# A change to a kernel

A Trainium2 kernel in Tile for eight cores. Each change is traced through the code before it is run; then its result is given, and at the end why.

## The inputs

From the reference program:

~~~python
D_MODEL = 1024
BATCH = 1
SEQ = 1024
DEPTH = 1
CHUNK = 64
HEAD_DIM = 64
POOL_WINDOWS = (2, 4, 8, 16)
POOL_WIDTH = D_MODEL // 4
POOL_GROUP = POOL_WIDTH // len(POOL_WINDOWS)
DSA_WIDTH = 3 * D_MODEL // 8
DSA_HEADS = DSA_WIDTH // HEAD_DIM
FOX_WIDTH = 3 * D_MODEL // 8
FOX_HEADS = FOX_WIDTH // HEAD_DIM
MIX_WIDTH = POOL_WIDTH + DSA_WIDTH + FOX_WIDTH
IDX_HEADS = 8
IDX_DIM = 32
DSA_TOPK_MAX = 256
DSA_QBLOCK = 32
FOX_QBLOCK = 128
RMS_EPS = 1e-6
IN_SIZES = (
    POOL_WIDTH, POOL_WIDTH,
    DSA_WIDTH, DSA_WIDTH, DSA_WIDTH, DSA_WIDTH,
    IDX_HEADS * IDX_DIM, IDX_DIM, IDX_HEADS,
    FOX_WIDTH, FOX_WIDTH, FOX_WIDTH, FOX_WIDTH,
    FOX_HEADS,
)
IN_COLS = 2 * POOL_WIDTH + 4 * DSA_WIDTH + IDX_HEADS * IDX_DIM + IDX_DIM + IDX_HEADS + 4 * FOX_WIDTH + FOX_HEADS
kernel_name = 'hybrid_pool_dsa_fox_chunk_causal'
_drawn_inputs = setup_float32
def setup_float32(seed: int = 0) -> dict:
    key = jax.random.key(0)
    ks = jax.random.split(key, 9)
    x = jax.random.normal(ks[0], (BATCH, SEQ, D_MODEL), jnp.float32)
    w_in = jax.random.normal(ks[1], (DEPTH, D_MODEL, IN_COLS), jnp.float32) * D_MODEL ** -0.5
    norm_g = 1.0 + 0.02 * jax.random.normal(ks[2], (DEPTH, D_MODEL), jnp.float32)
    pool_w = jax.random.normal(ks[3], (DEPTH, len(POOL_WINDOWS), POOL_GROUP, POOL_GROUP), jnp.float32) * POOL_GROUP ** -0.5
    pool_scale = 1.0 + 0.1 * jax.random.normal(ks[4], (DEPTH, POOL_WIDTH), jnp.float32)
    fox_bf = 3.0 + 0.5 * jax.random.normal(ks[5], (DEPTH, FOX_HEADS), jnp.float32)
    w_out = jax.random.normal(ks[6], (DEPTH, MIX_WIDTH, D_MODEL), jnp.float32) * MIX_WIDTH ** -0.5
    final_g = 1.0 + 0.02 * jax.random.normal(ks[7], (D_MODEL,), jnp.float32)
    return {'x': x, 'w_in': w_in, 'norm_g': norm_g, 'pool_w': pool_w, 'pool_scale': pool_scale,
            'fox_bf': fox_bf, 'w_out': w_out, 'final_g': final_g}
def setup_float32(seed=0):
    import zlib
    import numpy as np
    out = dict(_drawn_inputs(seed))
    spreads = {}
    factors = {'norm_g': 5.933, 'fox_bf': 4.402, 'final_g': 2.861}
    for name, (base, spread) in spreads.items():
        noise = np.random.default_rng([zlib.crc32(name.encode()), seed]).standard_normal(out[name].shape)
        drawn = base * np.exp(spread * noise) if base else spread * noise
        out[name] = __import__('jax').numpy.asarray(drawn.astype(out[name].dtype))
    for name, factor in factors.items():
        out[name] = (out[name] * factor).astype(out[name].dtype)
    return out
def setup_inputs():
    return {k: jnp.asarray(v).astype(jnp.bfloat16) for k, v in setup_float32(0).items()}
~~~

## The kernel

This version passes the check below.

~~~python
import contextlib
import numpy as np
from concourse import mybir
import concourse.bass as bass
F32 = mybir.dt.float32
F16 = mybir.dt.float16
BF = mybir.dt.bfloat16
ALU = mybir.AluOpType
ACT = mybir.ActivationFunctionType
GROUPS = [list(range(8))]
NITER = 9
NEG = -30000.0
def input_shard_spec():
    return {}
def _consts():
    p = np.arange(128)
    g, i = p // 16, p % 16
    lim = np.zeros((8, 128, 8), np.float32)
    pool = np.zeros((8, 128, 8, 128), np.float16)
    for c in range(8):
        pos = 128 * g + 16 * c + i
        n = (pos // 64 + 1) * 64
        n2 = 128 * (g + 1)
        lim[c, :, 0] = pos
        lim[c, :, 1] = n
        lim[c, :, 2] = 1024.0 / n2
        nn = np.maximum(n, 257).astype(np.float64)
        hi = np.sqrt(np.maximum(n2 - 256, 0) / 256.0) + 0.02
        lo = -np.sqrt(np.maximum(n2 / (nn - 255) - 1, 0)) - 0.02
        lo = np.where(n > 256, lo, -1.0)
        hi = np.where(n > 256, hi, 1.0)
        lim[c, :, 3] = 1 - 1024.0 / n2
        lim[c, :, 4] = -np.log(hi - lo)
        lim[c, :, 5] = -1024.0 / n2
        lim[c, :, 6] = -lo / (hi - lo)
        lim[c, :, 7] = np.where(n > 256, 3e38, -1e29)
        hpos = 128 * g + 16 * ((c + 7) % 8) + i
        for wi, wd in enumerate((2, 4, 8, 16)):
            cnt = np.minimum(pos + 1, wd).astype(np.float64)
            for s in range(2):
                src = pos if s == 0 else hpos
                d = pos[None, :] - src[:, None]
                m = ((d >= 0) & (d < wd) & (src[:, None] >= 0)) / cnt[None, :]
                if s == 1:
                    m = m * (src[:, None] // 16 == pos[None, :] // 16 - 1)
                else:
                    m = m * (src[:, None] // 16 == pos[None, :] // 16) - np.eye(128)
                pool[c, :, s * 4 + wi, :] = m
    cst = np.zeros((128, 408), np.float32)
    q2 = np.arange(128)
    cst[:, 0:128] = np.eye(128)
    cst[:, 128:256] = (q2[:, None] % 16 == (np.arange(128) // 8)[None, :])
    cst[:, 256:384] = (q2[:, None] <= q2[None, :])
    cst[:, 384:392] = (q2[:, None] // 16 == np.arange(8)[None, :])
    cst[:, 392:408] = (q2[:, None] // 8 == np.arange(16)[None, :])
    return lim, pool, cst
def kernel(tc, ins, outs):
    nc = tc.nc
    x, w_in, norm_g, pool_w = ins["x"], ins["w_in"], ins["norm_g"], ins["pool_w"]
    pool_scale, fox_bf, w_out, final_g = ins["pool_scale"], ins["fox_bf"], ins["w_out"], ins["final_g"]
    out = outs[0]
    lim_t, pool_t, cst_t = _consts()
    lim_d = nc.inline_tensor(lim_t, name="limtab")
    pool_d = nc.inline_tensor(pool_t, name="pooltab")
    one_d = nc.inline_tensor(np.ones((1, 6144), np.float16), name="onetab")
    cst_d = nc.inline_tensor(cst_t.astype(mybir.dt.np(BF)), name="csttab")
    pid = nc.sync.partition_id()
    wv = w_in[0].rearrange("(k p) c -> p k c", p=128)
    ENG = mybir.EngineType
    with contextlib.ExitStack() as es:
        sb = es.enter_context(tc.sbuf_pool(name="sb", bufs=1))
        wk = es.enter_context(tc.sbuf_pool(name="wk", bufs=2))
        ps = es.enter_context(tc.psum_pool(name="ps", bufs=2))
        es.enter_context(tc.manual_schedule())
        def T(shape, dt, name, tag=None):
            if tag:
                return sb.tile(shape, dt, name=name, tag=tag)
            return sb.tile(shape, dt, name=name)
        def big():
            return ps.tile([128, 1024], F32, name="big", tag="big", bufs=3)
        def small(shape=(128, 512), dt=F32):
            return ps.tile(list(shape), dt, name="small", tag="small", bufs=2)
        mm = nc.tensor.matmul
        dma = nc.sync.dma_start
        def later(inst, after):
            tc.add_manual_dep(inst.ins, after.ins.name, mybir.DependencyInfo(mybir.DependencyClass.Sync, mybir.DependencyReason.DATA), reason="later")
        def bcast(dst, src, **kw):
            with tc.collective(replica_groups=GROUPS, shared_outs=[dst], sems=1) as cc:
                o = kw.pop("view", dst)
                cc.remote_dma_broadcast_einops(o, src, remote_sem=cc.sems[0], **kw)
                cc.wait_inc(cc.sems[0], 16, acquire=[dst])
        ROWS = dict(repeat="R (g i) f -> S (R i) g f", sizes=dict(i=16))
        cst = T([128, 408], BF, "cst")
        nc.scalar.dma_start(out=cst[:], in_=cst_d[:, :])
        g8 = T([8, 128], BF, "g8")
        nc.scalar.dma_start(out=g8[:], in_=norm_g[0].rearrange("(k p) -> k p", k=8))
        nc.scalar.preload_act_table_set("natural_log_exp_and_others")
        xo = T([128, 1024], BF, "xo")
        dma(out=xo[:], in_=x[0].rearrange("(g c i) d -> c g i d", g=8, c=8)[bass.ds(pid, 1), :, :, :].rearrange("o g i d -> (o g) i d"))
        widx = T([128, 8, 296], BF, "widx", tag="s_e")
        dma(out=widx[:], in_=wv[:, :, 2048:2344])
        lim = T([128, 8], F32, "lim")
        dma(out=lim[:], in_=lim_d[bass.ds(pid, 1), :, :].rearrange("o p t -> (o p) t"))
        bfB = T([128, 6], BF, "bfB")
        dma(out=bfB[:], in_=fox_bf[0:1, :].broadcast_to([128, 6]))
        wff = T([128, 8, 6], BF, "wff")
        dma(out=wff[:], in_=wv[:, :, 3880:3886])
        wk_ = [T([128, 8, 384], BF, "wk%d" % a, tag="t_wk%d" % a) for a in range(2)]
        wv_ = [T([128, 8, 384], BF, "wv%d" % a, tag="t_wv%d" % a) for a in range(2)]
        wq_ = [T([128, 8, 384], BF, "wq%d" % a, tag="t_wq%d" % a) for a in range(2)]
        wg_ = [T([128, 8, 384], BF, "wg%d" % a) for a in range(2)]
        Qa = [T([67, 6, 128], F16, "QaF"), T([65, 6, 128], F16, "QaD")]
        Kg = [T([67, 128, 6, 8], F16, "KgF", tag="t_kg"), T([65, 128, 6, 8], F16, "KgD")]
        Vg = [T([128, 8, 390], F16, "VgF"), T([128, 8, 390], F16, "VgD")]
        dma(out=wk_[0][:], in_=wv[:, :, 2728:3112])
        dma(out=wq_[0][:], in_=wv[:, :, 2344:2728])
        for a in range(2):
            dma(out=Kg[a][64:65].rearrange("o m h g -> o (m h g)"), in_=one_d[:, :])
        dma(out=wv_[0][:], in_=wv[:, :, 3112:3496])
        def const(v, name):
            t = T([128, 1], F32, name)
            nc.vector.memset(t[:], v)
            return t
        eps, tiny, forty, one1 = const(1e-6, "eps"), const(1e-20, "tiny"), const(40.0, "forty"), const(1.0, "one1")
        th = const(0.5, "th")
        L = T([128, 1152], F16, "L")
        nc.gpsimd.memset(L[:].bitcast(F32), 0.0)
        key = T([128, 1024], F32, "key", tag="s_c")
        nc.gpsimd.iota(key[:], pattern=[[1, 1024]], base=0, channel_multiplier=0, allow_small_or_imprecise_dtypes=True)
        key8 = T([128, 8], F32, "key8")
        nc.gpsimd.tensor_copy(key8[:], key[:, 0:8])
        idb = cst[:, 0:128]
        idn = T([128, 128], F16, "idn")
        nc.gpsimd.tensor_copy(idn[:], idb)
        id32 = T([128, 128], F32, "id32")
        nc.gpsimd.tensor_copy(id32[:], idb)
        on32 = T([128, 128], F32, "on32")
        nc.gpsimd.memset(on32[:], 1.0)
        sel = T([128, 24], F32, "sel")
        nc.gpsimd.tensor_copy(sel[:], cst[:, 384:408])
        wrm = T([128, 512], F16, "wrm")
        nc.vector.memset(wrm[:], 0.0)
        psc_ = ps.tile([128, 1024], F32, name="score", tag="big", bufs=3)
        def warm(n):
            for _ in range(n):
                mm(psc_[:, 0:512], wrm[:, 0:128], wrm[:], start=True, stop=True)
        warm(8)
        gT = T([128, 8], F32, "gT")
        pg = small([128, 8], BF)
        nc.tensor.transpose(pg[:], g8[:], cst[0:8, 0:8])
        nc.vector.tensor_copy(gT[:], pg[:])
        px = small([128, 8, 128], BF)
        for k in range(8):
            nc.tensor.transpose(px[:, k, :], xo[:, 128 * k:128 * k + 128], idb)
        xg = T([128, 8, 128], F32, "xg", tag="s_f")
        hb = T([128, 8, 128], BF, "hb")
        lb = T([128, 8, 128], BF, "lb")
        HV = [slice(0, 4), slice(4, 8)]
        for s in HV:
            nc.vector.tensor_tensor(out=xg[:, s, :], in0=px[:, s, :], in1=gT[:, s, None].broadcast_to([128, 4, 128]), op=ALU.mult)
        for s in HV:
            nc.scalar.copy(hb[:, s, :], xg[:, s, :])
            nc.vector.tensor_tensor(out=lb[:, s, :], in0=xg[:, s, :], in1=hb[:, s, :], op=ALU.subtract)
        junkA = T([128, 1024], BF, "junkA")
        def rstd(xt, name):
            ss = T([128, 1], F32, "ss" + name)
            nc.scalar.activation(out=junkA[:], in_=xt, func=ACT.Square, accum_out=ss[:])
            nc.scalar.activation(out=ss[:], in_=ss[:], func=ACT.Ln, scale=1.0 / 1024, bias=eps[:])
            r = T([128, 1], F32, "r" + name)
            nc.scalar.activation(out=r[:], in_=ss[:], func=ACT.Exp, scale=-0.5)
            return r
        ro = rstd(xo[:], "o")
        dg = T([128, 128], F32, "dg")
        nc.gpsimd.tensor_scalar(out=dg[:], in0=id32[:], scalar1=ro[:], scalar2=None, op0=ALU.mult)
        addm = T([128, 1024], F32, "addm")
        nc.vector.tensor_scalar(out=addm[:], in0=key[:], scalar1=lim[:, 1:2], scalar2=-1e30, op0=ALU.is_ge, op1=ALU.mult)
        nc.vector.scalar_tensor_tensor(out=addm[:], in0=key[:], scalar=-1e-6, in1=addm[:], op0=ALU.mult, op1=ALU.add)
        def proj_T(w3, pt=None, ts=range(3)):
            pt = pt or small()
            for t in ts:
                for k in range(8):
                    mm(pt[:, 128 * t:128 * t + 128], w3[:, k, 128 * t:128 * t + 128], hT[:, k, :], start=(k == 0), stop=(k == 7))
            return pt
        def kproj(a, pt=None):
            kT = T([64, 16, 6, 8], F16, "kT%d" % a)
            pt = pt or proj_T(wk_[a])
            v = pt[:, 0:384].rearrange("p (t g i) -> p t g i", t=3, i=16)
            d = kT[:].rearrange("p i (t two) g -> p two t g i", two=2)
            nc.scalar.copy(d[:, 0], v[0:64])
            op = nc.scalar.copy(d[:, 1], v[64:128])
            bcast(Kg[a][0:64], kT[:].rearrange("p i h g -> p (i h g)"), view=Kg[a][0:64].rearrange("p (r i) h g -> p r (i h g)", r=8), repeat="R p f -> S p R f")
            return op
        def vproj(a):
            vo = vos[a]
            pv = small()
            for k in range(8):
                mm(pv[:, 0:384], hT[:, k, :], wv_[a][:, k, :], start=(k == 0), stop=(k == 7))
            op = nc.scalar.copy(vo[:, :, 0:64], pv[:, 0:384].rearrange("p (h d) -> p h d", d=64))
            bcast(Vg[a][:], vo[:].rearrange("p h d -> p (h d)"), **ROWS)
            return op
        def qproj(a):
            pt = proj_T(wq_[a])
            v = pt[:, 0:384].rearrange("p (t q) -> p t q", q=128)
            d = Qa[a][0:64].rearrange("p (t two) q -> p two t q", two=2)
            for j in range(2):
                if a == 0:
                    nc.vector.tensor_scalar(out=d[:, j], in0=v[64 * j:64 * j + 64], scalar1=0.125, scalar2=None, op0=ALU.mult)
                else:
                    nc.scalar.activation(out=d[:, j], in_=v[64 * j:64 * j + 64], func=ACT.Copy, scale=0.125)
        pi = small()
        for k in range(8):
            mm(pi[:, 0:296], hb[:, k, :], widx[:, k, :], start=(k == 0), stop=False)
        for k in range(4):
            mm(pi[:, 0:296], lb[:, k, :], widx[:, k, :], start=False, stop=False)
        prb = small()
        mm(prb[:, 0:128], on32[:], dg[:], start=True, stop=True)
        for k in range(4, 8):
            mm(pi[:, 0:296], lb[:, k, :], widx[:, k, :], start=False, stop=(k == 7))
        warm(4)
        rB = T([128, 128], F32, "rB")
        nc.scalar.copy(rB[:], prb[:, 0:128])
        hT = T([128, 8, 128], F16, "hT")
        for s in HV:
            nc.vector.tensor_tensor(out=hT[:, s, :], in0=xg[:, s, :], in1=rB[:, None, :].broadcast_to([128, 4, 128]), op=ALU.mult)
        zi = T([128, 296], F32, "zi")
        nc.scalar.activation(out=zi[:, 256:296], in_=pi[:, 256:296], func=ACT.Copy, scale=ro[:])
        nc.scalar.activation(out=zi[:, 0:256], in_=pi[:, 0:256], func=ACT.Copy, scale=ro[:])
        k3 = T([128, 96], F16, "k3")
        nc.vector.tensor_copy(k3[:, 0:32], zi[:, 256:288])
        nc.vector.tensor_copy(k3[:, 64:96], zi[:, 256:288])
        nc.vector.tensor_tensor(out=k3[:, 32:64], in0=zi[:, 256:288], in1=k3[:, 0:32], op=ALU.subtract)
        pk = small([96, 128], F16)
        nc.tensor.transpose(pk[:], k3[:], idn[:])
        ptk = proj_T(wk_[0], ts=[0, 1])
        k3T = T([96, 128], F16, "k3T")
        k3op = nc.vector.tensor_copy(k3T[:], pk[:])
        ikg = T([96, 8, 128], F16, "ikg")
        bcast(ikg[:], k3T[:], repeat="R p f -> S p R f")
        iqv = zi[:, 0:256].rearrange("p (h d) -> p h d", h=8)
        q3 = T([128, 8, 96], F16, "q3")
        nc.scalar.copy(q3[:, :, 32:64], iqv)
        nc.vector.tensor_copy(q3[:, :, 0:32], iqv)
        nc.vector.tensor_tensor(out=q3[:, :, 64:96], in0=iqv, in1=q3[:, :, 0:32], op=ALU.subtract)
        A = T([128, 16, 8], F32, "A")
        nc.gpsimd.tensor_tensor(
            out=A[:], in0=cst[:, 128:256].rearrange("p (q h) -> p q h", h=8),
            in1=zi[:, None, 288:296].broadcast_to([128, 16, 8]), op=ALU.mult)
        vos = [T([128, 6, 65], F16, "vo%d" % a) for a in range(2)]
        nc.gpsimd.memset(Qa[0][64:67], -1.0)
        for a in range(2):
            nc.gpsimd.memset(Qa[a][64:65].bitcast(F32), 0.0)
            nc.gpsimd.memset(vos[a][:, :, 64:65], 1.0)
        on16 = T([128, 128], F16, "on16")
        nc.gpsimd.memset(on16[:], 1.0)
        PTs = [T([128, 8, 128], F16, "PT%d" % j) for j in range(3)]
        for t in PTs:
            nc.gpsimd.memset(t[:, 4:8, 0:64], 0.0)
        pq2 = big()
        pq = small([96, 8, 128], F16)
        for h in range(8):
            nc.tensor.transpose(pq[:, h, :], q3[:, h, :], idn[:])
        proj_T(wk_[0], ptk, ts=[2])
        pl = pq2
        mm(pl[:, 0:8], A[:].rearrange("p q h -> p (q h)"), sel[:, 0:8], start=True, stop=True)
        iqT = T([96, 128, 8], F16, "iqT", tag="t_iqT")
        nc.scalar.copy(iqT[:, 64:128, :].rearrange("p q h -> p h q"), pq[:, :, 64:128])
        nc.vector.tensor_copy(iqT[:, 0:64, :].rearrange("p q h -> p h q"), pq[:, :, 0:64])
        iwc = T([128, 8], F32, "iwc")
        nc.vector.tensor_copy(iwc[:], pl[:, 0:8])
        nc.vector.tensor_tensor(
            out=L[:].rearrange("p (g c) -> p g c", c=144)[:, :, 0:16],
            in0=sel[:, None, 8:24].broadcast_to([128, 8, 16]), in1=iwc[:, :, None].broadcast_to([128, 8, 16]), op=ALU.mult)
        later(dma(out=wk_[1][:], in_=wv[:, :, 896:1280]), k3op)
        k0op = kproj(0, ptk)
        pff = small()
        for k in range(8):
            mm(pff[:, 0:6], hT[:, k, :], wff[:, k, :], start=(k == 0), stop=(k == 7))
        warm(3)
        u = T([128, 6], F32, "u")
        nc.vector.tensor_tensor(out=u[:], in0=pff[:, 0:6], in1=bfB[:], op=ALU.add)
        ua = T([128, 6], F32, "ua")
        nc.scalar.activation(out=ua[:], in_=u[:], func=ACT.Abs)
        nc.scalar.activation(out=ua[:], in_=ua[:], func=ACT.Exp, scale=-1.0)
        nc.scalar.activation(out=ua[:], in_=ua[:], func=ACT.Ln, bias=one1[:])
        lf = T([128, 6], F32, "lf")
        lfop = nc.vector.scalar_tensor_tensor(out=lf[:], in0=u[:], scalar=0.0, in1=ua[:], op0=ALU.min, op1=ALU.subtract)
        lc = T([128, 2, 8, 6], F32, "lc")
        lfg = lc[:, 0]
        nc.gpsimd.memset(lc[:, 1, 0, :], 0.0)
        bcast(lfg, lf[:], **ROWS)
        def forget_rows():
            for g in range(1, 8):
                nc.gpsimd.tensor_tensor(out=lc[:, 1, g, :], in0=lc[:, 1, g - 1, :], in1=lc[:, 0, g - 1, :], op=ALU.add)
            l16 = T([128, 2, 2, 48], F16, "l16")
            lcv = lc[:].rearrange("p a g h -> p a (g h)")
            nc.gpsimd.tensor_copy(l16[:, 0], lcv)
            nc.gpsimd.tensor_tensor(out=l16[:, 1], in0=lcv, in1=l16[:, 0], op=ALU.subtract)
            pf = small()
            for j in range(4):
                mm(pf[:, 0:48], (cst[:, 256:384], on16[:])[j // 2], l16[:, j % 2, j // 2, :], start=(j == 0), stop=(j == 3))
            Fc = T([128, 48], F32, "Fc")
            F16t = T([128, 2, 48], F16, "F16t")
            nc.vector.tensor_copy(Fc[:].rearrange("p (h g) -> p h g", h=6), pf[:, 0:48].rearrange("p (g h) -> p h g", h=6))
            nc.vector.tensor_copy(F16t[:, 0, :], Fc[:])
            op = nc.vector.tensor_tensor(out=F16t[:, 1, :], in0=Fc[:], in1=F16t[:, 0, :], op=ALU.subtract)
            for a in range(2):
                dma(out=Kg[0][65 + a:66 + a].rearrange("o m h g -> o m (h g)"), in_=F16t[:, a, :])
            return op
        maskC = T([128, 1024], F16, "maskC")
        def dots(g):
            n = 128 * (g + 1)
            pd = big()
            for h0 in range(0, n, 512):
                m = min(512, n - h0)
                rhs = ikg[:].rearrange("p r (g i) -> p g r i", i=16)[:, h0 // 128:(h0 + m) // 128]
                mm(pd[:, h0:h0 + m], iqT[:, 16 * g:16 * g + 16, :].rearrange("p q h -> p (q h)"), rhs, start=True, stop=True)
            R = wk.tile([128, 1024], F16, name="R", tag="R", bufs=3)
            if g % 2 == 1:
                nc.scalar.activation(out=R[:, 0:n], in_=pd[:, 0:n], func=ACT.Relu)
            else:
                nc.vector.tensor_scalar(out=R[:, 0:n], in0=pd[:, 0:n], scalar1=0.0, scalar2=None, op0=ALU.max)
            return R
        def score(g, R):
            n = 128 * (g + 1)
            for h0 in range(0, n, 512):
                m = min(512, n - h0)
                mm(psc_[:, h0:h0 + m], L[:, 128 * g:128 * g + 128], R[:, h0:h0 + m], start=(g == 7), stop=(g == (0 if h0 == 0 else 4)))
        Rs = {7: dots(7), 6: dots(6)}
        mop = nc.vector.tensor_scalar(out=maskC[:], in0=key[:], scalar1=lim[:, 0:1], scalar2=NEG, op0=ALU.is_gt, op1=ALU.mult)
        for w_, c0 in ((wv_[1], 1280), (wg_[1], 3496), (wg_[0], 1664)):
            later(dma(out=w_[:], in_=wv[:, :, c0:c0 + 384]), mop)
        warm(2)
        for g in range(7, -1, -1):
            score(g, Rs[g])
            if g >= 2:
                Rs[g - 2] = dots(g - 2)
        bst = T([128, 2, 6], F32, "bst")
        for a in range(2):
            nc.vector.bn_stats(out=bst[:, a, :], in_=psc_[:, 512 * a:512 * a + 512])
        mv = T([128, 2], F32, "mv")
        nc.vector.bn_aggr(out=mv[:], in_=bst[:])
        m2 = T([128, 1], F32, "m2")
        va = T([128, 1], F32, "va")
        t1 = T([128, 1], F32, "t1")
        nc.vector.scalar_tensor_tensor(out=m2[:], in0=mv[:, 0:1], scalar=lim[:, 3:4], in1=mv[:, 0:1], op0=ALU.mult, op1=ALU.mult)
        nc.vector.scalar_tensor_tensor(out=va[:], in0=m2[:], scalar=mv[:, 1:2], in1=tiny[:], op0=ALU.add, op1=ALU.max)
        nc.vector.tensor_scalar(out=t1[:], in0=mv[:, 0:1], scalar1=lim[:, 5:6], scalar2=None, op0=ALU.mult)
        nc.scalar.activation(out=va[:], in_=va[:], func=ACT.Ln, scale=lim[:, 2:3])
        rs = T([128, 1], F32, "rs")
        nc.scalar.activation(out=rs[:], in_=va[:], func=ACT.Exp, scale=-0.5, bias=lim[:, 4:5])
        nb = T([128, 1], F32, "nb")
        nc.scalar.activation(out=nb[:], in_=rs[:], func=ACT.Identity, scale=t1[:], bias=lim[:, 6:7])
        sc = T([128, 1024], F32, "sc", tag="s_d")
        nc.vector.tensor_tensor(out=sc[:], in0=psc_[:], in1=addm[:], op=ALU.add)
        u16 = T([128, 1024], F16, "u16")
        nc.scalar.activation(out=u16[:], in_=sc[:], func=ACT.Relu, scale=rs[:], bias=nb[:])
        qproj(0)
        fop = forget_rows()
        wp = T([128, 8, 512], BF, "wp")
        later(dma(out=wp[:], in_=wv[:, :, 0:512]), fop)
        vproj(0)
        kproj(1)
        vproj(1)
        def load_q1(after):
            later(dma(out=wq_[1][:], in_=wv[:, :, 512:896]), after)
            dma(out=ptab[:], in_=pool_d[bass.ds(pid, 1), :, :, :].rearrange("o p s t -> (o p) s t"))
            dma(out=pw[:], in_=pool_w[0].rearrange("g c d -> c g d"))
            dma(out=psc[:], in_=pool_scale[0:1, :].broadcast_to([64, 256]))
        ptab = T([128, 8, 128], F16, "ptab")
        pw = T([64, 4, 64], BF, "pw")
        psc = T([64, 256], BF, "psc")
        gF = T([128, 1024], BF, "gF")
        def load_out(after):
            wo5 = T([128, 3, 1024], BF, "wo5", tag="t_wk0")
            wo0 = T([128, 2, 1024], BF, "wo0", tag="t_wq0")
            wo2 = T([128, 3, 1024], BF, "wo2", tag="t_wv0")
            wov = w_out[0].rearrange("(k p) c -> p k c", p=128)
            later(dma(out=wo5[:], in_=wov[:, 5:8]), after)
            dma(out=wo0[:], in_=wov[:, 0:2])
            dma(out=wo2[:], in_=wov[:, 2:5])
            dma(out=gF[:], in_=final_g[:].rearrange("(o d) -> o d", o=1).broadcast_to([128, 1024]))
            return [wo0[:, 0], wo0[:, 1], wo2[:, 0], wo2[:, 1], wo2[:, 2], wo5[:, 0], wo5[:, 1], wo5[:, 2]]
        mixed = T([128, 1024], F16, "mixed")
        G = T([128, 1024], F16, "G")
        mx = T([128, 18], F32, "mx")
        nm16 = T([128, 12], F16, "nm16")
        junkS = T([128, 1024], BF, "junkS")
        junk16 = T([128, 1024], F16, "junk16")
        def max_S(a, h, mask=None):
            pS = big()
            kk = 67 if a == 0 else 64
            for hf in range(2):
                rhs = Kg[a][0:kk, :, h, 4 * hf:4 * hf + 4].rearrange("p m g -> p g m")
                mm(pS[:, 512 * hf:512 * hf + 512], Qa[a][0:kk, h, :], rhs, start=True, stop=mask is None)
                if mask is not None:
                    mm(pS[:, 512 * hf:512 * hf + 512], idn[:], mask[:, 512 * hf:512 * hf + 512], start=False, stop=True)
            return pS
        def fox_evac(pS):
            S16 = wk.tile([128, 1024], F16, name="S16", tag="S16", bufs=2)
            return S16, nc.scalar.copy(S16[:], pS[:])
        def fox_max(h, S16):
            nc.vector.tensor_scalar(out=junk16[:], in0=S16[:], scalar1=1.0, scalar2=-60000.0, op0=ALU.mult, op1=ALU.max, accum_out=mx[:, h:h + 1])
        def dsa_max(h, pS):
            for hf in range(2):
                c = slice(512 * hf, 512 * hf + 512)
                mm(pS[:, c], Qa[1][0:64, h, :], Kg[1][0:64, :, h, 4 * hf:4 * hf + 4].rearrange("p m g -> p g m"), start=True, stop=True)
                nc.vector.tensor_tensor_reduce(out=junkS[:, c], in0=pS[:, c], in1=maskD[:, c], op0=ALU.add, op1=ALU.max, scale=1.0, scalar=-1e30, accum_out=mx[:, 6 + 6 * hf + h:7 + 6 * hf + h])
            nc.vector.tensor_scalar(out=nm16[:, 6 + h:7 + h], in0=mx[:, 6 + h:7 + h], scalar1=mx[:, 12 + h:13 + h], scalar2=-1.0, op0=ALU.max, op1=ALU.mult)
        def negmax(a, h0, n):
            j0 = 6 * a + h0
            if a == 0:
                nc.vector.tensor_scalar(out=nm16[:, j0:j0 + n], in0=mx[:, j0:j0 + n], scalar1=-1.0, scalar2=None, op0=ALU.mult)
            pm = small()
            for j in range(n):
                mm(pm[64:65, 128 * j:128 * j + 128], nm16[:, j0 + j:j0 + j + 1], idn[:], start=True, stop=True)
            nc.scalar.copy(Qa[a][64:65, h0:h0 + n, :], pm[64:65, 0:128 * n].rearrange("p (h q) -> p h q", q=128))
        def att_S(a, h, mask):
            pS = big()
            kk = 67 if a == 0 else 65
            for kb in range(8):
                q0 = 0 if kb < 4 else 64
                o = kb * 128 if kb < 4 else 512 + (kb - 4) * 64
                w = 128 - q0
                mm(pS[:, o:o + w], Kg[a][0:kk, :, h, kb], Qa[a][0:kk, h, q0:128], start=True, stop=False)
                m1 = min(128, 16 * (kb + 1)) if a == 0 else 128
                mm(pS[:, o:o + m1 - q0], mask[:, 128 * kb:128 * kb + 128], idn[:, q0:m1], start=False, stop=True)
            return pS
        cnt = [0]
        def att_E(pS):
            pt = PTs[cnt[0] % 3]
            cnt[0] += 1
            nc.scalar.activation(out=pt[:, 0:4, :], in_=pS[:, 0:512].rearrange("p (k q) -> p k q", q=128), func=ACT.Exp)
            nc.scalar.activation(out=pt[:, 4:8, 64:128], in_=pS[:, 512:768].rearrange("p (k q) -> p k q", q=64), func=ACT.Exp)
            return pt
        def att_V(a, h, pt, po):
            for kb in range(8):
                mm(po[:, 65 * h:65 * h + 65], pt[:, kb, :], Vg[a][:, kb, 65 * h:65 * h + 65], start=(kb == 0), stop=(kb == 7))
        def att_fin(po, c0):
            rv = T([128, 6], F32, "rv%d" % c0)
            pv = po[:, 0:390].rearrange("p (h e) -> p h e", e=65)
            nc.vector.reciprocal(rv[:, :, None], pv[:, :, 64:65])
            o = T([128, 6, 64], F16, "o%d" % c0)
            nc.vector.tensor_tensor(out=o[:], in0=pv[:, :, 0:64], in1=rv[:, :, None].broadcast_to([128, 6, 64]), op=ALU.mult)
            return o
        def gate(o, c0, eng):
            eng.tensor_tensor(out=mixed[:, c0:c0 + 384], in0=o[:].rearrange("p h d -> p (h d)"), in1=G[:, c0:c0 + 384], op=ALU.mult)
        def silu_1(pz, c0, n):
            gr = wk.tile([128, 768], F32, name="gr", tag="gr", bufs=1)
            ge = wk.tile([128, 768], F32, name="ge", tag="ge", bufs=1)
            gh = wk.tile([128, 768], F16, name="gh", tag="gh", bufs=1)
            nc.scalar.activation(out=gr[:, 0:n], in_=pz, func=ACT.Relu, bias=forty[:])
            nc.scalar.copy(gh[:, 0:n], pz)
            return gr, ge, gh, c0, n
        def silu_2(t):
            gr, ge, gh, c0, n = t
            nc.scalar.activation(out=ge[:, 0:n], in_=gr[:, 0:n], func=ACT.Exp, scale=-1.0, bias=forty[:])
        def silu_3(t):
            gr, ge, gh, c0, n = t
            gs = wk.tile([128, 768], F16, name="gs", tag="gs", bufs=1)
            nc.scalar.activation(out=ge[:, 0:n], in_=ge[:, 0:n], func=ACT.Ln, bias=one1[:])
            nc.scalar.activation(out=gs[:, 0:n], in_=ge[:, 0:n], func=ACT.Exp, scale=-1.0)
            nc.gpsimd.tensor_tensor(out=G[:, c0:c0 + n], in0=gh[:, 0:n], in1=gs[:, 0:n], op=ALU.mult)
        def gates():
            pgz = big()
            for (o0, n0, wt) in ((0, 384, lambda k: wg_[0][:, k, :]), (384, 128, lambda k: wg_[1][:, k, 0:128]), (512, 256, lambda k: wg_[1][:, k, 128:384])):
                for k in range(8):
                    mm(pgz[:, o0:o0 + n0], hT[:, k, :], wt(k), start=(k == 0), stop=(k == 7))
            return pgz
        def pool_1():
            ppv = small()
            for k in range(8):
                mm(ppv[:], hT[:, k, :], wp[:, k, :], start=(k == 0), stop=(k == 7))
            pvs = T([128, 256], F16, "pvs")
            pvop = nc.scalar.copy(pvs[:], ppv[:, 0:256])
            t = silu_1(ppv[:, 256:512], 0, 256)
            pvg = T([128, 8, 256], F16, "pvg")
            bcast(pvg[:], pvs[:], repeat="R p f -> S p R f")
            pvh = T([128, 256], F16, "pvh")
            hbk = (pid + 7) % 8
            dma(out=pvh[:], in_=pvg[:, bass.ds(hbk, 1), :].rearrange("p o f -> p (o f)"))
            pws = T([64, 256], F16, "pws")
            nc.gpsimd.tensor_tensor(out=pws[:], in0=pw[:].rearrange("p g d -> p (g d)"), in1=psc[:], op=ALU.mult)
            return pvs, pvh, pws, pvop, t
        cn = T([128, 1], F32, "cn")
        ta = T([128, 1], F32, "ta")
        w = 0.5
        S16s = {}
        for it in range(NITER):
            w *= 0.5
            nc.vector.tensor_scalar(out=junk16[:], in0=u16[:], scalar1=th[:], scalar2=0.0, op0=ALU.is_ge, op1=ALU.add, accum_out=cn[:])
            nc.vector.tensor_scalar(out=ta[:], in0=cn[:], scalar1=256.0, scalar2=2 * w, op0=ALU.is_ge, op1=ALU.mult)
            step, op = (w, ALU.subtract) if it < NITER - 1 else (2.0 ** -11, ALU.add)
            nc.vector.scalar_tensor_tensor(out=th[:], in0=ta[:], scalar=step, in1=th[:], op0=op, op1=ALU.add)
            if it == 0:
                pgz = gates()
                zt = silu_1(pgz[:, 0:768], 256, 768)
                S16s[0], sop = fox_evac(max_S(0, 0, maskC))
                load_q1(sop)
                S16s[1] = fox_evac(max_S(0, 1, maskC))[0]
            if it >= 3:
                fox_max(it - 3, S16s[it - 3])
                if it <= 6:
                    S16s[it - 1] = fox_evac(max_S(0, it - 1, maskC))[0]
            if it == 3:
                silu_2(zt)
            if it == 4:
                silu_3(zt)
                pvs, pvh, pws, pvop, zt = pool_1()
                wo = load_out(pvop)
            if it == 5:
                negmax(0, 0, 3)
                poF = small()
                pts = [att_E(att_S(0, 0, maskC))]
                silu_2(zt)
                silu_3(zt)
            if it == 8:
                negmax(0, 3, 3)
            if 6 <= it:
                h = it - 5
                pts.append(att_E(att_S(0, h, maskC)))
                att_V(0, h - 1, pts[h - 1], poF)
        c16 = T([128, 1024], F16, "c16")
        nc.vector.tensor_scalar(out=c16[:], in0=u16[:], scalar1=th[:], scalar2=0.0, op0=ALU.is_ge, op1=ALU.add, accum_out=cn[:])
        qproj(1)
        for h in (4, 5):
            pts.append(att_E(att_S(0, h, maskC)))
            att_V(0, h - 1, pts[h - 1], poF)
        att_V(0, 5, pts[5], poF)
        w2 = T([128, 1024], F32, "w2", tag="s_c")
        nc.vector.scalar_tensor_tensor(out=w2[:], in0=c16[:], scalar=-1e30, in1=sc[:], op0=ALU.mult, op1=ALU.add)
        oh = T([128, 8], F32, "oh")
        rj = T([128, 1], F32, "rj")
        nc.vector.tensor_scalar(out=rj[:], in0=cn[:], scalar1=-1.0, scalar2=255.0, op0=ALU.mult, op1=ALU.add)
        nc.vector.tensor_scalar(out=rj[:], in0=rj[:], scalar1=7.0, scalar2=0.0, op0=ALU.min, op1=ALU.max)
        m8 = T([128, 8], F32, "m8")
        nc.vector.max(out=m8[:], in_=w2[:])
        nc.vector.tensor_scalar(out=oh[:], in0=key8[:], scalar1=rj[:], scalar2=None, op0=ALU.is_equal)
        tau = T([128, 1], F32, "tau")
        oj = T([128, 8], F32, "oj")
        nc.vector.tensor_tensor_reduce(out=oj[:], in0=oh[:], in1=m8[:], op0=ALU.mult, op1=ALU.add, scale=1.0, scalar=0.0, accum_out=tau[:])
        nc.vector.tensor_scalar(out=tau[:], in0=tau[:], scalar1=-1e29, scalar2=lim[:, 7:8], op0=ALU.max, op1=ALU.min)
        maskD = T([128, 1024], F16, "maskD")
        nc.vector.tensor_scalar(out=maskD[:], in0=sc[:], scalar1=tau[:], scalar2=NEG, op0=ALU.is_lt, op1=ALU.mult)
        mT = T([128, 8, 128], F16, "mT", tag="t_iqT")
        def mix_T(k0, k1):
            pt = small([128, 8, 128], F16)
            for k in range(k0, k1):
                nc.tensor.transpose(pt[:, k, :], mixed[:, 128 * k:128 * k + 128], idn[:])
            nc.scalar.copy(mT[:, k0:k1, :], pt[:, k0:k1, :])
        def out_mm(py2, k0, k1):
            for hf in range(2):
                for k in range(k0, k1):
                    mm(py2[:, 512 * hf:512 * hf + 512], mT[:, k, :], wo[k][:, 512 * hf:512 * hf + 512], start=False, stop=(k == 4))
        oF = att_fin(poF, 640)
        gate(oF, 640, nc.gpsimd)
        poD = small()
        pM = big()
        pts = {}
        dsa_max(0, pM)
        for h in range(6):
            if h < 5:
                dsa_max(h + 1, pM)
            negmax(1, h, 1)
            if h == 4:
                mix_T(5, 8)
            pts[h] = att_E(att_S(1, h, maskD))
            if h >= 1:
                att_V(1, h - 1, pts[h - 1], poD)
            if h == 2:
                ppT = small()
                for w in range(4):
                    mm(ppT[0:64, 128 * w:128 * w + 128], pvs[:, 64 * w:64 * w + 64], ptab[:, w, :], start=True, stop=False)
                    mm(ppT[0:64, 128 * w:128 * w + 128], pvh[:, 64 * w:64 * w + 64], ptab[:, 4 + w, :], start=False, stop=True)
                pT = T([64, 512], F16, "pT")
                nc.scalar.copy(pT[:], ppT[0:64, :])
            if h == 3:
                py = small()
                for w in range(4):
                    mm(py[:, 64 * w:64 * w + 64], pT[:, 128 * w:128 * w + 128], pws[:, 64 * w:64 * w + 64], start=True, stop=True)
                nc.vector.tensor_tensor(out=mixed[:, 0:256], in0=py[:, 0:256], in1=G[:, 0:256], op=ALU.mult)
        mix_T(0, 2)
        py2 = big()
        for hf in range(2):
            mm(py2[:, 512 * hf:512 * hf + 512], idn[:], xo[:, 512 * hf:512 * hf + 512], start=True, stop=False)
        out_mm(py2, 5, 8)
        att_V(1, 5, pts[5], poD)
        out_mm(py2, 0, 2)
        gate(att_fin(poD, 256), 256, nc.vector)
        mix_T(2, 5)
        out_mm(py2, 2, 5)
        ry = rstd(py2[:], "y")
        y = T([128, 1024], F32, "y", tag="s_e")
        nc.vector.tensor_tensor(out=y[:], in0=py2[:], in1=gF[:], op=ALU.mult)
        yo = T([128, 1024], BF, "yo")
        nc.vector.tensor_scalar(out=yo[:], in0=y[:], scalar1=ry[:], scalar2=None, op0=ALU.mult)
        ya = T([128, 8, 1024], BF, "ya", tag="t_kg")
        bcast(ya[:], yo[:], repeat="R p f -> S p R f")
        for c in range(8):
            eng = nc.sync if c % 2 == 0 else nc.scalar
            eng.dma_start(out=out[0].rearrange("(g c i) d -> c g i d", g=8, c=8)[c], in_=ya[:, c, :])
~~~

## The check

Each version is built for the chip and then run in the instruction-level simulator with its race detector on. The run must end, and the outputs must be finite and agree with the reference within bounds. A version can fail by a data race, a semaphore race, a deadlock, NaN or inf, wrong values, a read of memory that it has not written, or a refusal by the build. The simulator fills memory that was never written with NaN and refuses most reads of bytes that still belong to an earlier tile. Tile gives a tile its slot at its first write; tiles of one tag take their slots in the order in which the code first writes them, while other ready work may be reordered; a deadlock over slots is found when the kernel is built. The race detector takes semaphore waits and drains, with what follows from them, as order. Queue order serves between TensorE's matmuls and transposes, except in the row-tile case below; on another engine it does not order a compute instruction's write after an earlier compute instruction's read, whatever the distance. It also counts as data races, when nothing orders them, two engines on one PSUM bank and 32-partition quadrant, reads included; two matmuls from different row tiles of one tiling mode into one bank and quadrant; and two Pool instructions in which different Q7 cores both read or both write the same 16 partitions, the cores being counted from each operand's start partition. A wait on an engine's compute instruction covers its earlier compute instructions. Most reads of SBUF or PSUM bytes last written under another tensor's name are refused, padding included.

## Change 1, to the kernel above

~~~diff
--- before.py
+++ after.py
@@ -2,6 +2,7 @@
 import numpy as np
 from concourse import mybir
 import concourse.bass as bass
+from concourse.libnrt import PhysicalAddress, get_dma_mask_from_physical, logical_to_physical_core_id
 F32 = mybir.dt.float32
 F16 = mybir.dt.float16
 BF = mybir.dt.bfloat16
@@ -594,7 +595,15 @@
         yo = T([128, 1024], BF, "yo")
         nc.vector.tensor_scalar(out=yo[:], in0=y[:], scalar1=ry[:], scalar2=None, op0=ALU.mult)
         ya = T([128, 8, 1024], BF, "ya", tag="t_kg")
-        bcast(ya[:], yo[:], repeat="R p f -> S p R f")
+        with tc.collective(replica_groups=GROUPS, shared_outs=[ya[:]], sems=1) as cc:
+            for arm in tc.SwitchCoreId([ENG.Pool]):
+                rank = arm.logical % 8
+                chip = [logical_to_physical_core_id(arm.logical - rank + r, arm.node_id_4) for r in range(8)]
+                masks = [get_dma_mask_from_physical(c, chip[0]) for c in chip]
+                pa = PhysicalAddress.from_phys(chip[0], node_id=arm.node_id_4)
+                cc.remote_dma(ya[:, rank, :], yo[:], remote_sem=cc.sems[0], pid=pa.pnc, routing_id=pa.rid, dma_engine_mask=masks[rank])
+                if rank == 0:
+                    cc.wait_inc(cc.sems[0], sum(bin(m).count("1") for m in masks), acquire=[ya[:]])
         for c in range(8):
             eng = nc.sync if c % 2 == 0 else nc.scalar
             eng.dma_start(out=out[0].rearrange("(g c i) d -> c g i d", g=8, c=8)[c], in_=ya[:, c, :])
~~~

### Trace

1. Hunks in order. Hunk one imports `PhysicalAddress`, `get_dma_mask_from_physical` and `logical_to_physical_core_id`. Hunk two removes `bcast(ya[:], yo[:], repeat="R p f -> S p R f")` and opens a collective on `shared_outs=[ya[:]]` with one semaphore, a Pool switch over core ids, one `cc.remote_dma` per arm from `yo` into `ya[:, rank, :]`, and a `wait_inc` under `if rank == 0`. Tag `t_kg` (KgF, then `ya`) and the eight output DMAs are touched without being edited.

2. Names. `ENG = mybir.EngineType` already stands in the kernel, so `ENG.Pool` resolves. `GROUPS` is `[list(range(8))]`. The loop variable `c` of the comprehension is local to it, and the later `for c in range(8)` sets its own. The bodies of the three imports and of `SwitchCoreId` are left out, so their signatures cannot be judged here.

3. Operand shapes. `yo` is [128, 1024] BF, 2048 bytes per partition. `ya[:, rank, :]` is [128, 1024] BF, at byte offset 2048*rank. Rank 0 fills bytes 0 to 2047, rank 3 bytes 6144 to 8191, rank 7 bytes 14336 to 16383. The eight slices tile the 16384 bytes with no overlap. Shape and dtype agree, so the copy itself is legal.

4. Where does each copy land? `chip[0]` is the physical id of logical core `arm.logical - rank`. The target is `pa = PhysicalAddress.from_phys(chip[0], ...)`, with `pid=pa.pnc`. This does not depend on the rank: arms 0, 3 and 7 all address core 0. The removed call carried an S dimension in its destination, by which every core received all eight slices. After the change only core 0 receives anything.

5. Semaphore count. Core 0 waits for the sum of the set bits of all eight masks, and each sender uses `masks[rank]`. If a remote DMA raises the semaphore once per masked engine, the sum is the total of all eight senders, and only the full total meets the wait. The removed call waited for 16, which fits two engines per sender. Core 0 therefore holds complete data when its wait passes, on that reading of the increments.

6. Is the slot on core 0 safe when a peer writes? `ya` shares `t_kg` with KgF, whose last readers are the matmuls of `att_S(0, 5, maskC)`. The removed broadcast used the same slot and the same `shared_outs` form; the peers' readiness handshake is inside `tc.collective` and is left out. No unordered access follows from the printed lines.

7. What do cores 1 to 7 hold in `ya`? Their arms execute `cc.remote_dma` to core 0, with no local write. The guard `if rank == 0` leaves them without a wait or acquire. Nothing else in the kernel writes `ya`.

8. Do cores 1 to 7 read `ya`? The loop `for c in range(8)` with `eng.dma_start(out=..., in_=ya[:, c, :])` stands outside the switch, at its old indentation, so every core runs all eight. On core 1, c = 0 reads bytes 0 to 2047 of all 128 partitions. KgF is [67, 128, 6, 8] F16, 12288 bytes on partitions 0 to 66. Partitions 0 to 66 thus hold KgF's keys, last written under another tensor's name. Partitions 67 to 127 of this slot were written by no tile.

9. The middle trip c = 4 reads bytes 8192 to 10239, again KgF bytes. Trip c = 7 reads 14336 to 16383, beyond KgF's 12288 and never written on any partition. Could a receipt from a peer fill these? Step 4 excludes it, since all eight arms target `chip[0]`.

10. Would only core 0's output count? That would decide a comparison of values, but the reads on cores 1 to 7 occur before any comparison, and the simulator refuses these reads of foreign or never written bytes whichever output is compared. No line guards those reads by rank.

11. Weighing. The certain fault is the read of `ya` on seven cores with no writer there; it holds on every schedule. Less certain are a builder refusal of the one-arm wait, or the read surfacing as NaN in an output. The forecast is a refused read of memory never written, or still another tile's, at the output DMAs.

Verdict before the run: it reads memory that it has not written, or goes out of bounds (chance of passing: 17 in 100).

### Result

The version read memory that it had not written, or went out of bounds.

~~~text
concourse.bass_interp.WorkerFailure: Worker process crashed during simulation: 7 (exit code 1), 8 (exit code 1)
Worker 7 raised RuntimeError: Attempt to read data for sbuf tensor ya_1201 (id: 144) accessed memory that's potentially conflicting with
- KgF_132 (line 78, id: 23)
(The other workers' errors are in this exception's `raised`, and on stderr.)
~~~

## Trying a fix

Step 8 found it: worker 7's refused read of `ya_1201`, on bytes of `KgF_132` (line 78), is an output DMA on a core that received nothing. Only rank 0 may read `ya`. The DMAs move to a Pool switch, hence the Pool queue.

~~~diff
--- before.py
+++ after.py
@@ -605,5 +605,6 @@
                 if rank == 0:
                     cc.wait_inc(cc.sems[0], sum(bin(m).count("1") for m in masks), acquire=[ya[:]])
-        for c in range(8):
-            eng = nc.sync if c % 2 == 0 else nc.scalar
-            eng.dma_start(out=out[0].rearrange("(g c i) d -> c g i d", g=8, c=8)[c], in_=ya[:, c, :])
+        for arm in tc.SwitchCoreId([ENG.Pool]):
+            if arm.logical % 8 == 0:
+                for c in range(8):
+                    nc.gpsimd.dma_start(out=out[0].rearrange("(g c i) d -> c g i d", g=8, c=8)[c], in_=ya[:, c, :])
~~~

Core 0 reads `ya` after the acquire that covers all eight slices; cores 1 to 7 no longer read it, so no foreign byte is touched. The main risk is that the check also compares the outputs of cores 1 to 7, which now stay unwritten. A second is how the builder treats arms with no instruction and a wait carried into another switch. The first weighs most. Chance of passing: 56 in 100.

The patched version passed the check.

The pass confirms that the refused reads were the output DMAs on cores that received nothing, and the patch cures that. It does not show which cores' outputs are compared, and the patched version was not run on a chip. The patch gives up the stores on cores 1 to 7, whose `out` stays unwritten, and the split over the SP and ACT queues. That the builder takes empty arms in a second switch was a guess at left-out lines; it held.

## Why change 1 failed

The rule that decides the case comes from the check: most reads of bytes last written under another tensor's name are refused, and the output DMAs' reads of `ya` are among them. The removed `bcast` protected these reads, since its push filled `ya` on every receiver.

A chip would not refuse the read; the seven cores would store stale keys and leftover bytes. Whether that harms depends on which core's output is used, which no printed line says.

The trace in hindsight. Steps 7 to 9 decided it: no writer of `ya` on seven cores, KgF's bytes beneath, all eight reads unguarded.

False in step 7: "leaves them without a wait or acquire". The join pads the other arms up to the largest announced count, so reads after it are declared to wait there too; that orders them but writes no bytes, and the cause stands.

Step 4 took `PhysicalAddress` and its ids from unprinted code, step 5 guessed one increment per masked engine, and step 6 left the handshake open; the patched version's run raises no fault on any of the three in the simulator.

Step 11's doubt of a builder refusal is settled: the kernel built and ran. Step 10's question stays half open: the patched version passed with `out` unwritten on seven cores, but no printed line says what is compared.

To carry over. When a broadcast to all cores becomes a send to fewer cores, check every read of the destination that the dropped cores still execute, and find who writes those bytes on each core that no longer receives.
